# A change to a kernel

A Trainium2 kernel in raw Bass. Each change is traced through the code before it is run; then its result is given, and at the end why.

## The inputs

From the reference program:

~~~python
D_MODEL = 2048
BATCH = 1
SEQ = 256
DEPTH = 2
DEC_BATCH = 1
DEC_SEQ = 64
PAST_LEN = 512
CHUNK = 64
QBLOCK = 128
HEAD_DIM = 64
MIX_WIDTH = D_MODEL
GROUP_WIDTH = MIX_WIDTH // 4
A_HEADS = GROUP_WIDTH // HEAD_DIM
A_KV_HEADS = 2
A_WINDOW = 128
A_WIN_CHUNKS = A_WINDOW // CHUNK
B_HEADS = 4
B_QK_DIM = 64
B_V_DIM = GROUP_WIDTH // B_HEADS
C_HEADS = 8
C_Q_RANK = 384
C_KV_RANK = 128
C_NOPE = 64
C_ROPE = 32
C_V_DIM = GROUP_WIDTH // C_HEADS
ROPE_THETA = 10000.0
D_HEADS = 8
D_HEAD_DIM = GROUP_WIDTH // D_HEADS
D_FF = 4 * D_MODEL
PLE_DIM = 256
NORM_EPS = 1e-6
NEG = -1e30
IN_SPLITS = (A_HEADS * HEAD_DIM, A_KV_HEADS * HEAD_DIM, A_KV_HEADS * HEAD_DIM,
             B_HEADS * 2 * B_QK_DIM, B_HEADS * 2 * B_QK_DIM, B_HEADS * B_V_DIM,
             C_Q_RANK, C_KV_RANK, C_ROPE,
             D_HEADS * D_HEAD_DIM, D_HEADS * D_HEAD_DIM, D_HEADS * D_HEAD_DIM, D_HEADS)
IN_WIDTH = sum(IN_SPLITS)
kernel_name = 'hybrid_stream_encoder_step'
~~~

The reference program's inputs, by name, type and shape:

~~~text
x_prompt: float32 [1, 256, 2048]
x_sample: float32 [1, 64, 2048]
p_prompt: float32 [2, 1, 256, 256]
p_sample: float32 [2, 1, 64, 256]
cache_a_k: float32 [2, 1, 128, 2, 64]
cache_a_v: float32 [2, 1, 128, 2, 64]
cache_b_k: float32 [2, 1, 512, 4, 2, 64]
cache_b_v: float32 [2, 1, 512, 4, 128]
cache_c_kv: float32 [2, 1, 512, 128]
cache_c_krope: float32 [2, 1, 512, 32]
cache_d_k: float32 [2, 1, 512, 8, 64]
cache_d_v: float32 [2, 1, 512, 8, 64]
cache_d_logf: float32 [2, 1, 512, 8]
g_mix: float32 [2, 2048]
w_in: float32 [2, 2048, 4392]
a_gq: float32 [2, 64]
a_gk: float32 [2, 64]
a_sinks: float32 [2, 8]
b_gq: float32 [2, 64]
b_gk: float32 [2, 64]
b_lq1: float32 [2, 64]
b_lk1: float32 [2, 64]
b_lq2: float32 [2, 64]
b_lk2: float32 [2, 64]
b_gout: float32 [2, 128]
c_gcq: float32 [2, 384]
c_wq_up: float32 [2, 384, 768]
c_gckv: float32 [2, 128]
c_wkv_up: float32 [2, 128, 1024]
c_gqn: float32 [2, 64]
c_gkn: float32 [2, 64]
c_gqr: float32 [2, 32]
c_gkr: float32 [2, 32]
d_gq: float32 [2, 64]
d_gk: float32 [2, 64]
d_bf: float32 [2, 8]
w_out: float32 [2, 2048, 2048]
g_mlp: float32 [2, 2048]
w_up: float32 [2, 2048, 8192]
w_down: float32 [2, 8192, 2048]
g_ple: float32 [2, 2048]
w_ple: float32 [2, 256, 2048]
w_ple_gate: float32 [2, 2048, 2048]
~~~

## The kernel

This version passes the check below. Parts that the changes do not touch are left out, as marked.

~~~python
import concourse.bass as bass
from concourse import mybir
from contextlib import ExitStack
DM, SEQ, DSEQ, PAST, DEPTH = 2048, 256, 64, 512, 2
TOK = SEQ + DSEQ
CHUNK, WINDOW = 64, 128
HD = 64
ROPE, CQR, CKVR = 32, 384, 128
FF, PLE = 8192, 256
EPS = 1e-6
NEG = -1e30
KB = DM // 128
UK = 2
XW = 256 + 128
RING = 4
FG = FF // DM
W_A, W_B, W_C, W_D = 0, 768, 2304, 2848
CEXT, DEXT = HD + ROPE, HD + 2
KEYS = PAST + DSEQ
ALLK = KEYS + SEQ
T_ID, T_TRI, T_NDA, T_NDB, T_MC, T_MD, T_NDS, T_COS, T_SIN, T_END = (
# ... lines 22 to 25 left out
VOFF, _n = {}, 0
for _name, _w in VECS:
    VOFF[_name] = _n
    _n += _w
VW = _n
GROUPS = "AABBCCDD"
MAPS = 4
def items_of(group):
    return [((0, 1), 0, 128), ((2, 3), 128, 128)] if group == "B" else [((m,), m * HD, HD) for m in range(MAPS)]
ITEMS = [(j, maps, col, w) for j, g in enumerate(GROUPS) for maps, col, w in items_of(g)]
N_ITEMS = len(ITEMS)
N_MAPS = MAPS * len(GROUPS)
def build(nc, I, O):
# ... lines 39 to 42 left out
    with ctx:
        f32r = mybir.dt.float32r
        top = [nc.sbuf_base + (-nc.sbuf_base) % 64]
        def sb(name, shape, dtype=f32, at=None):
            words = 1
            for n in shape[1:]:
                words *= n
            if at is None:
                at = top[0]
                top[0] += 4 * (words + (-words) % 8)
            return nc.alloc_sbuf_tensor_at(name, shape, dtype, offset=at)
        def sem(name):
            return ctx.enter_context(nc.semaphore(name))
        at = top[0]
        x = sb("x", [128, KB, TOK])
        proj_b = sb("proj_b", [128, 3, 1536], at=at)
        early = top[0]
# ... lines 60 to 62 left out
        xw = sb("xw", [128, KB, XW], f32r, early)
        xv = sb("xv", [128, KB, 256], f32r, early + 4 * KB * XW)
        kext = sb("kext", [128, 7, MAPS, CEXT])
# ... lines 66 to 71 stand in the diff
        at = top[0]
        kT = sb("kT", [128, MAPS, ALLK])
        qT = sb("qT", [128, MAPS, TOK])
        vtok = sb("vtok", [128, 7, 256])
        prob = sb("prob", [128, 4, 960])
        probT = sb("probT", [128, 704])
        xhi = sb("xhi", [128, KB, TOK], f32r, at)
        xlo = sb("xlo", [128, KB, TOK], f32r, at + 4 * KB * TOK)
        assert at + 8 * KB * TOK <= top[0]
# ... lines 81 to 87 stand in the diff
        ones = sb("ones", [128, 128])
        eps = sb("eps", [128, 1])
        at = top[0]
        arena = sb("arena", [128, KB * TOK])
        hlo = sb("hlo", [128, KB, TOK], f32r, at)
        proj_d = arena[:, 0:3 * 1544].rearrange("p (t n) -> p t n", t=3)
        plout = arena[:, :].rearrange("p (b n) -> p b n", b=KB)
        otok = sb("otok", [128, 3, 256])
        otmp = sb("otmp", [128, 3, 256])
        flog = sb("flog", [128, 7, 8])
        fcum = sb("fcum", [128, 7, 8])
        fsm = sb("fsm", [128, 8, 24])
# ... lines 100 to 112 left out
        at = top[0]
        proj_ac = sb("proj_ac", [128, 3, 768], at=at)
# ... lines 115 to 122 left out
        sq = prob[:, :, :].rearrange("p a b -> p (a b)")
        ps = ctx.enter_context(nc.psum_tensor("ps", [128, 8, 512], f32))
        psf = ps[:, :, :].rearrange("p b n -> p (b n)")
        ident = table[:, T_ID:T_ID + 128]
        tri = table[:, T_TRI:T_TRI + 128]
        cos = table[:, T_COS:T_COS + 48].rearrange("p (t n) -> p t n", t=3)
        sin = table[:, T_SIN:T_SIN + 48].rearrange("p (t n) -> p t n", t=3)
        def proj(g):
            return proj_ac if g in "AC" else proj_b if g == "B" else proj_d
        def v(name):
            w = dict(VECS)[name]
            return vec[:, VOFF[name]:VOFF[name] + w]
        raw_loaded = [sem(f"raw_loaded{i}") for i in range(RING)]
        unit_used = sem("unit_used")
# ... lines 137 to 139 left out
        wout_added = sem("wout_added")
# ... lines 141 to 155 left out
        proj_copied = sem("proj_copied")
        sq_ready = sem("sq_ready")
        ssq_ready = sem("ssq_ready")
        root_ready = sem("root_ready")
        group_ready = sem("group_ready")
        prep_full = sem("prep_full")
        prep_copied = [sem("prep_copied_act"), sem("prep_copied_dve")]
        ext_ready = sem("ext_ready")
        lat_full = sem("lat_full")
        lat_copied = [sem("lat_copied_act"), sem("lat_copied_dve")]
        fz_ready = sem("fz_ready")
        fz_act = sem("fz_act")
        flog_ready = sem("flog_ready")
        fcum_full = sem("fcum_full")
# ... lines 170 to 180 left out
        job_out = sem("job_out")
        oT_full = sem("oT_full")
        hid_copied = sem("hid_copied")
        mix_loaded = sem("mix_loaded")
        vec_loaded = sem("vec_loaded")
        kc_loaded = sem("kc_loaded")
        vc_loaded = sem("vc_loaded")
        fc_loaded = sem("fc_loaded")
# ... lines 189 to 205 left out
        UNITS, TAIL0 = 408, 108
# ... lines 207 to 218 left out
        CHUNK_AT = {c[0]: c for cs in WIN.values() for c in cs}
        GROUP_OF = {c[0]: g for g, cs in WIN.items() for c in cs}
        N_WIN = len(CHUNK_AT)
        DONE_A, DONE_B, DONE_D, DONE_C = 2, 5, 9, 11
        FILL = {0: {"prep": 7, "copied": 1, "T0": 9, "T1": 7, "T2": 10, "V2": 1, "T3": 9, "V3": 1, "out": 3},
                1: {"prep": 3, "copied": 1, "T0": 8, "T1": 11, "V1": 1, "T2": 10, "V2": 1, "T3": 9, "V3": 1, "out": 3},
                2: {"prep": 8, "copied": 1, "S0": 3, "T0": 12, "V0": 2, "T1": 10, "out": 8},
                3: {"prep": 10, "copied": 1, "S0": 5, "T0": 12, "T1": 14, "V1": 2, "out": 8}}
# ... lines 227 to 234 stand in the diff
            return [(no, u, t) for no, units, _, _, _ in WIN[g] for u in range(units) for t in range(3)]
        AT, OUT_AT = {}, {}
        STREAM = [(no, u) for no, u, t in pieces("A") if t == 0]
        N_UP = len(STREAM)
        N_WU = sum(c[1] for c in CHUNK_AT.values())
        _todo = pieces("B") + pieces("D") + pieces("C")
        for _j, _places in FILL.items():
# ... lines 242 to 245 left out
        assert not _todo and len(STREAM) == N_WU
        for _round, _jobs in enumerate(((4, 5), (6, 7))):
# ... lines 248 to 255 stand in the diff
                    _n += _w
            assert _n == KB * _parts
        assert len(STREAM) == TAIL0
        POS = {unit: i for i, unit in enumerate(STREAM)}
# ... lines 260 to 265 left out
        USED, _n = {}, N_UP
        for _j in range(len(GROUPS)):
# ... lines 268 to 274 stand in the diff
        KEYS_AT = {j: USED[j - 1, "PREP"] + RING if j else RING for j in range(len(GROUPS))}
# ... lines 276 to 284 left out
        NORM = {n: i for i, n in enumerate(["A", "B", "O2", "O3", "C", "L4", "L5", "D"])}
        N_NORM = len(NORM)
# ... lines 287 to 300 left out
        KEXTENT = {"A": HD, "B": HD, "C": CEXT, "D": DEXT}
# ... lines 302 to 306 left out
            return psf[:, (q % 2) * 1024:(q % 2) * 1024 + 960]
# ... lines 308 to 315 stand in the diff
            return cached_keys(g) + DSEQ
        def kdT(j):
            return kT[0:KEXTENT[GROUPS[j]], :, :]
        def kext_of(g):
            w = KEXTENT[g]
            return kext[:, :, :, :].rearrange("p a b c -> p (a b c)")[:, 0:7 * MAPS * w].rearrange(
                "p (t m c) -> p t m c", t=7, m=MAPS)
        def qext_of(g):
            w = KEXTENT[g]
            return qext[:, :, :, :].rearrange("p a b c -> p (a b c)")[:, 0:3 * MAPS * w].rearrange(
                "p (t m c) -> p t m c", t=3, m=MAPS)
# ... lines 327 to 338 left out
        def cached_key_src(j, m, t):
            g = GROUPS[j]
            return kcache[:, t, m * HD:(m + 1) * HD] if g in "AB" else kext_of(g)[:, t, m, :]
# ... lines 342 to 348 stand in the diff
            if g == "A":
# ... lines 350 to 352 left out
        def _(sp):
            def hold(s, value):
                sp.wait_ge(s, value)
                sp.sem_inc(sp_passed, 1)
            def load(l, q4, u, dst_cols, src, tail=False):
# ... lines 358 to 360 left out
                else:
                    sp.wait_ge(unit_used, l * UNITS + 4 * q4 + u + 1)
# ... lines 363 to 515 left out
            def hold(s, value):
                pool.wait_ge(s, value)
                pool.sem_inc(pool_passed, 1)
# ... lines 519 to 545 left out
        KC = [1, 2, 3, 4, 6, 6, 7, 8]
        VC = [1, 2, 3, 4, 4, 4, 5, 6]
        @block.tensor
        def _(pe):
            mm = nc.tensor.matmul
            def hold(s, value):
                pe.wait_ge(s, value)
                pe.sem_inc(pe_passed, 1)
# ... lines 554 to 618 left out
            def w_out_block(l, r, b, part):
# ... lines 620 to 627 left out
                at = POS[f"out{r}", b // per_unit]
# ... lines 629 to 643 left out
            def prep(l, j):
                g = GROUPS[j] if j != "lat" else None
                for i, (what, m) in enumerate(PREP[j]):
# ... lines 647 to 650 left out
                    if what in ("q", "cq", "kn", "ckvn"):
# ... lines 652 to 659 left out
                        tr(ps[0:w, b, s:s + DSEQ], src(2)[0:DSEQ, :]).then_inc(prep_full, 1)
                    else:
                        for t in range(3 if g == "A" else 0, 4):
# ... lines 663 to 680 stand in the diff
                    else:
                        last.then_inc(unit_used, 3)
# ... lines 683 to 698 stand in the diff
                S, K, km = scores(q), KEXTENT[g], (0 if g == "A" else m)
# ... lines 700 to 731 left out
            def weigh_values(l, it):
                j, maps, col, w = ITEMS[it]
# ... lines 734 to 746 left out
            def attention(l, j):
# ... lines 748 to 756 left out
                for i, it in enumerate(its):
                    following = ITEMS[it + 1][1] if it + 1 in its else ()
                    fill(l, j, f"S{i}")
# ... lines 760 to 765 stand in the diff
                        for m in following:
# ... lines 767 to 786 left out
            for k in range(KB):
# ... lines 788 to 791 left out
                tr(ps[:, k % 8, 256:TOK], arena[0:DSEQ, k * 128:(k + 1) * 128]).then_inc(x_full, 1)
            pe.sem_inc(unit_used, RING)
            with pe.Fori(0, DEPTH) as l:
                hold(half_free, l * CHUNKS + 2)
                for no, u, t in pieces("A"):
                    w_in_piece(l, no, u, t)
                    if (no, u, t) == (0, 7, 2):
                        hold(acc_ready, l * 3 + 1)
                        for tile in range(3):
                            last = mm(ps[:, 3, tile:tile + 1], acc[:, tile * 128:(tile + 1) * 128], ones[:, 0:1],
# ... lines 802 to 831 stand in the diff
                    if g in "AB":
                        hold(kc_loaded, 16 * (l * KC[-1] + KC[j]))
# ... lines 834 to 882 left out
        def norm_views(name):
# ... lines 884 to 889 left out
            if name[0] == "L":
                return [(kext[:, :, :, 0:HD], 7, MAPS, HD, 0), (qext[:, :, :, 0:HD], 3, MAPS, HD, 28),
                        (qext[:, :, :, HD:CEXT], 3, MAPS, ROPE, 40)]
            return [(otok[:, :, :].rearrange("p t (h d) -> p t h d", d=128), 3, 2, 128, 0)]
# ... lines 894 to 900 stand in the diff
            if what == "cq":
                return cqT[:, m * TOK:(m + 1) * TOK], ps[:, b, 0:TOK]
# ... lines 903 to 906 left out
            K = KEXTENT[GROUPS[j]]
# ... lines 908 to 916 left out
        def _(act):
            A = nc.scalar.activation
            def halves(l, units):
                for n in units:
                    s = n % RING
                    _, _, nk, ncol, _ = CHUNK_AT[STREAM[n][0]]
                    act.wait_ge(raw_loaded[s], 16 * (l * SLOT + n // RING + 1))
                    act.wait_ge(unit_used, l * UNITS + n + 1)
                    A(whi[:, s, 0:nk * ncol], ring[:, s, 0:nk * ncol], ACT.Copy).then_inc(hi_ready, 1)
            def gain_pass(l):
                halves(l, (0,))
                act.wait_ge(half_free, l * CHUNKS + 2)
                for b in range(KB):
                    A(xw[:, b, 0:TOK], x[:, b, :], ACT.Copy, scale=gains[:, 0, b:b + 1]).then_inc(gained, 1)
                    if b in (2, 5, 8):
                        halves(l, (b // 3 + 1,))
            def upper_halves(l, n, slots=range(RING)):
                for s in slots:
                    act.wait_ge(raw_loaded[s], 16 * (l * SLOT + n + 1))
                    act.wait_ge(unit_used, l * UNITS + RING * n + s + 1)
                    A(whi[:, s, :], ring[:, s, :], ACT.Copy).then_inc(hi_ready, 1)
# ... lines 938 to 940 left out
                    A(t1[:, b % 2, :], t0[:, b % 2, :], ACT.Sigmoid).then_inc(sig_ready, 1)
# ... lines 942 to 954 stand in the diff
                    spans[w] = (min(lo, o), max(hi, o + t * h))
# ... lines 956 to 961 stand in the diff
                    act.wait_ge(prep_full, l * N_PREP + prep_no(j, i) + 1)
                    dst, src = prep_target(j, what, m, i % 4)
                    A(dst, src, ACT.Copy).then_inc(prep_copied[0], 1)
# ... lines 965 to 979 left out
            def attention(l, j):
                its = [i for i, it in enumerate(ITEMS) if it[0] == j]
                halves(l, HALVES.get((j, "copied"), ()))
                exps(l, j, its[0], ITEMS[its[0]][1])
# ... lines 984 to 989 stand in the diff
                    halves(l, HALVES.get((j, f"T{i}"), ()))
# ... lines 991 to 998 left out
                        exps(l, j, it + 1, following)
# ... lines 1000 to 1005 stand in the diff
                halves(l, HALVES.get((j, "out"), ()))
                if j == len(GROUPS) - 1:
                    upper_halves(l, TAIL0 // RING, (0, 1))
                for fb in range(2):
                    act.wait_ge(oT_full, l * 16 + 2 * j + fb + 1)
                    dst = hhi if GROUPS[j] == "D" else hid
                    A(dst[:, 2 * j + fb, :], ps[:, 4 - fb, 0:TOK], ACT.Copy).then_inc(hid_copied, 1)
            act.wait_ge(cleared, 1)
            with act.Fori(0, DEPTH) as l:
# ... lines 1015 to 1019 left out
                act.wait_ge(proj_copied, l * N_WIN + DONE_A)
                norm(l, "A")
                for j, g in enumerate(GROUPS):
                    if j == 2:
                        act.wait_ge(lam_in, l + 1)
                        A(lam[:, 2:4], lam[:, 0:2], ACT.Exp).then_inc(lam_exp, 1)
                        act.wait_ge(proj_copied, l * N_WIN + DONE_B)
                        norm(l, "B", HALVES[2, "prep"][0:1])
                        halves(l, HALVES[2, "prep"][1:])
                    if j == 4:
# ... lines 1030 to 1055 stand in the diff
                    attention(l, j)
# ... lines 1057 to 1073 left out
        def _(dve):
# ... lines 1075 to 1077 left out
            def done(ins):
                count[0] += 1
                ins.then_inc(step, 1)
                dve.wait_ge(step, here[0] + count[0])
            here = [None]
            def mul(out, a, b):
                return V.tensor_tensor(out, a, b, ALU.mult)
            def add(out, a, b):
                return V.tensor_tensor(out, a, b, ALU.add)
# ... lines 1087 to 1117 left out
            def copy_chunk(l, no):
                _, units, nk, ncol, c0 = CHUNK_AT[no]
# ... lines 1120 to 1124 left out
                for t in range(3):
                    if t < 2:
                        dve.wait_ge(proj_full, l * 2 * N_WIN + 2 * no + t + 1)
                    else:
                        dve.wait_ge(unit_used, l * UNITS + POS[no, units - 1] + 1 + RING)
# ... lines 1130 to 1135 left out
                V.scalar_tensor_tensor(out=dst[0:DSEQ, :], in0=src[DSEQ:128, :], scalar=rtok[0:DSEQ, 2:3], in1=dst[0:DSEQ, :],
                                       op0=ALU.mult, op1=ALU.add).then_inc(proj_copied, 1)
            def filled(l, j, place):
# ... lines 1139 to 1141 left out
                for r, b, part in OUT_AT.get((j, place), []):
# ... lines 1143 to 1146 left out
                    if b % OUT_UNIT[r] < OUT_UNIT[r] - 1:
                        dve.wait_ge(wout_full, l * KB // 2 + b // 2 + 1)
# ... lines 1149 to 1167 stand in the diff
                return proj(g)[:, :, a:b].rearrange("p t (h d) -> p t h d", d=d)
            def rope(x1, x2, c, s, a, b):
                mul(a, x2, s)
                done(mul(b, x1, s))
                mul(x1, x1, c)
# ... lines 1173 to 1178 stand in the diff
                    dve.wait_ge(prep_full, l * N_PREP + prep_no(j, i) + 1)
                    dst, src = prep_target(j, what, m, i % 4)
                    V.tensor_copy(dst, src).then_inc(prep_copied[1], 1)
            def bias_and_max(l, j, maps):
                g, hh = GROUPS[j], j % 2
                for m in maps:
# ... lines 1185 to 1203 left out
                    if g == "A":
                        sink = v("a_sinks")[:, q:q + 1].broadcast_to([128, 3])
                        done(V.tensor_tensor(mx[:, q, :], mx[:, q, :], sink, ALU.max))
                        V.tensor_tensor(es[:, q, :], sink, mx[:, q, :], ALU.subtract).then_inc(sink_ready, 1)
                    V.tensor_scalar(sm[:, q, :], mx[:, q, :], -scale_of(g), None, ALU.mult).then_inc(shift_ready, 1)
            def attention(l, j):
                g, hh = GROUPS[j], j % 2
# ... lines 1211 to 1216 stand in the diff
                    following = ITEMS[it + 1][1] if it + 1 in its else ()
# ... lines 1218 to 1237 left out
                        dve.wait_ge(out_ready, l * N_ITEMS + it)
# ... lines 1239 to 1244 stand in the diff
                    o = ps[:, 4, 0:3 * w].rearrange("p (t d) -> p t d", t=3)
# ... lines 1246 to 1251 left out
                    else:
                        done(last)
                        V.tensor_copy(otmp[:, 0, 0:1], otok[:, 0, 0:1]).then_inc(out_copied, 1)
                    filled(l, j, f"V{i}")
                if g == "B":
                    norm(l, f"O{j}")
                    gain(otok[:, :, :].rearrange("p t (h d) -> p t h d", d=128), v("b_gout"), 3, 2, 128).then_inc(job_out, 1)
                else:
                    V.tensor_copy(otmp[:, 0, 1:2], otok[:, 0, 0:1]).then_inc(job_out, 1)
# ... lines 1261 to 1283 left out
            with dve.Fori(0, DEPTH) as l:
# ... lines 1285 to 1299 left out
                gain(heads("A", 512, 640), v("a_gk"), 3, 2, HD).then_inc(group_ready, 1)
                for j, g in enumerate(GROUPS):
                    if j == 2:
# ... lines 1303 to 1307 left out
                        gain(heads("B", 512, 1024), v("b_gk"), 3, 8, HD).then_inc(group_ready, 1)
                    if j == 4:
# ... lines 1310 to 1314 left out
                        a = otmp[:, 0, 0:48].rearrange("p (t n) -> p t n", t=3)
                        b = otmp[:, 0, 48:96].rearrange("p (t n) -> p t n", t=3)
# ... lines 1317 to 1400 stand in the diff
                    prep(l, j)
# ... lines 1402 to 1405 left out
                dve.wait_ge(stored["D"], 16 * N_STORED["D"] * (l + 1))
# ... lines 1407 to 1417 left out
                with dve.Fori(0, FG) as g:
# ... lines 1419 to 1423 left out
                    for c in range(4):
                        for m in range(4):
                            block_done(l, MLP0 + 64 * g + 8 * c, 4 + 8 * g + c, m)
                            ins = V.scalar_tensor_tensor(out=t0[:, m % 2, :], in0=ps[:, 4 * (c % 2) + m, 0:TOK], scalar=0.0,
# ... lines 1428 to 1508 left out
    for tile, first in enumerate((0, 128, PAST)):
# ... lines 1510 to 1519 left out
    arrays, I, O = {}, {}, {}
# ... lines 1521 to 1523 left out
        I[name] = nc.dram_tensor(f"in_{name}", a.shape, mybir.dt.from_np(a.dtype), kind="ExternalInput").ap()
# ... lines 1525 to 1529 left out
~~~

## The check

Each version is built for the chip and then run in the instruction-level simulator with its race detector on. The run must end, and the outputs must be finite and agree with the reference within bounds. A version can fail by a data race, a semaphore race, a deadlock, NaN or inf, wrong values, a read of memory that it has not written, or a refusal by the build. The simulator fills memory that was never written with NaN and refuses most reads of bytes that still belong to an earlier tile.

## Change 1, to the kernel above

~~~diff
--- before.py
+++ after.py
@@ -66,6 +66,8 @@
         qext = sb("qext", [128, 3, MAPS, CEXT])
         cqT = sb("cqT", [128, 3 * TOK + 64])
         ckvT = sb("ckvT", [128, ALLK])
+        vtok5 = sb("vtok5", [128, 7, 256])
+        assert top[0] <= early + 4 * KB * (XW + 256)
         top[0] = early + 4 * KB * (XW + 256)
         kcache = sb("kcache", [128, 4, 256])
         wlo = sb("wlo", [128, RING, 1024], f32r, top[0] - 4 * RING * 1024)
@@ -81,7 +83,9 @@
         at = top[0]
         ring = sb("ring", [128, RING, 1024])
         rlo = sb("rlo", [128, RING, 1024], f32r, at)
+        at = top[0]
         whi = sb("whi", [128, RING, 1024], f32r)
+        ahead = sb("ahead", [128, 3072], at=at)
         table = sb("table", [128, T_END])
         vec = sb("vec", [128, VW])
         gains = sb("gains", [128, 3, KB])
@@ -227,8 +231,9 @@
         OUT_K = [(0, 8), (8, 12)]
         OUT_PARTS = (2, 1)
         OUT_UNIT = (1, 2)
-        OUT_FILL = {4: {"norm": 4, "lat": 8, "T0": 1, "T1": 1, "T2": 1, "T3": 1},
-                    5: {"lat": 8, "copied": 1, "T0": 2, "T1": 2, "T2": 2, "T3": 1},
+        LAT_AT = {(4, "lat"): 0, (4, "T0"): 1}
+        OUT_FILL = {4: {"norm": 4, "lat": 6, "T0": 2, "T1": 2, "T2": 2, "T3": 2},
+                    5: {"copied": 2, "T0": 3, "T1": 3, "T2": 3, "T3": 3},
                     6: {"norm": 4, "prep": 1, "T0": 1, "T1": 1, "T2": 1, "T3": 1},
                     7: {"prep": 1, "T0": 2, "T1": 2, "T2": 1, "T3": 1}}
         def pieces(g):
@@ -248,8 +253,8 @@
             _n, _parts = 0, OUT_PARTS[_round]
             for _j in _jobs:
                 for _place, _w in OUT_FILL[_j].items():
-                    if _place == "lat":
-                        STREAM += [("lat", 4 * (_j - 4) + i) for i in range(4)]
+                    if (_j, _place) in LAT_AT:
+                        STREAM += [("lat", 4 * LAT_AT[_j, _place] + i) for i in range(4)]
                     OUT_AT[_j, _place] = [(_round, (_n + i) // _parts, (_n + i) % _parts) for i in range(_w)]
                     STREAM += [(f"out{r}", b // OUT_UNIT[r]) for r, b, part in OUT_AT[_j, _place]
                                if part == 0 and b % OUT_UNIT[r] == 0]
@@ -268,7 +273,7 @@
             for _place in ("norm", "lat", "prep", "PREP", "copied", "S0", "T0", "V0", "S1", "T1", "V1",
                            "T2", "V2", "T3", "V3", "PV", "out", "OT"):
                 _n += sum(t == 2 for no, u, t in AT.get((_j, _place), []))
-                _n += 4 * (_place == "lat" and _j in (4, 5))
+                _n += 4 * ((_j, _place) in LAT_AT)
                 _n += sum(part == OUT_PARTS[r] - 1 and b % OUT_UNIT[r] == OUT_UNIT[r] - 1
                           for r, b, part in OUT_AT.get((_j, _place), []))
                 USED[_j, _place] = _n
@@ -308,8 +313,11 @@
         def transposed(it):
             b = 2 * (ITEMS[it][1][-1] % 2)
             return ps[:, b, :], ps[:, b + 1, :]
-        def lat_bank(i):
-            return (3 + i) % 5
+        def lat_bank(hh, i):
+            return 5 + i % 3 if hh else (3 + i) % 5
+        def latent_values(hh):
+            return vtok5 if hh else vtok
+        CUM = ps[:, 0, 0:56]
         def cached_keys(g):
             return WINDOW if g == "A" else PAST
         def samples(g):
@@ -342,7 +350,7 @@
         def values(j, col, w, t):
             g, hh = GROUPS[j], j % 2
             if g == "C":
-                return vtok[:, t, col:col + w]
+                return latent_values(hh)[:, t, col:col + w]
             if t < 4:
                 return vtok[:, t, 0:HD] if g == "A" else vtok[:, t, col:col + w]
             tile = {4: 2, 5: 0, 6: 1}[t]
@@ -663,18 +671,18 @@
                             src = kcache[:, t, 0:CKVR] if what == "ckvc" else cached_key_src(j, m, t)
                             last = tr(ps[0:src.shape[1], b, t * 128:(t + 1) * 128], src)
                         last.then_inc(prep_full, 1)
-            def latents(l, j):
-                hh = j - 4
+            def latents(l, hh):
                 hold(pad_cleared, l + 1)
                 a, d = prep_waits(l, "lat", len(PREP["lat"]))
                 hold(prep_copied[0], a)
                 hold(prep_copied[1], d)
                 if hh:
-                    hold(hid_copied, l * 16 + 2 * j)
+                    hold(wout_added, l * 2 * KB + OUT_AT[4, "T0"][0][1])
+                first = 5 * hh
                 w = [unit(l, POS["lat", 4 * hh + k])[:, 0:MAPS * CEXT] for k in range(3)]
                 for t in range(3):
                     for k in range(3):
-                        last = mm(ps[:, t, 0:MAPS * CEXT], cqT[:, k * TOK + t * 128:k * TOK + t * 128 + 128],
+                        last = mm(ps[:, first + t, 0:MAPS * CEXT], cqT[:, k * TOK + t * 128:k * TOK + t * 128 + 128],
                                   w[k], start=(k == 0), stop=(k == 2))
                     if t < 2:
                         last.then_inc(lat_full, 1)
@@ -683,16 +691,37 @@
                 wk = unit(l, POS["lat", 4 * hh + 3])[:, 0:512]
                 for i in range(7):
                     off = i * 128 if i < 5 else KEYS + (i - 5) * 128
-                    if i in (2, 3, 4):
-                        hold(lat_copied[1], l * 12 + 6 * hh + i - 1)
-                    if i == 5:
-                        hold(lat_copied[0], l * 8 + 4 * hh + 1)
-                    if i == 6:
-                        hold(lat_copied[1], l * 12 + 6 * hh + 4)
-                    last = mm(ps[:, lat_bank(i), :], ckvT[:, off:off + 128], wk, start=True, stop=True)
+                    if hh:
+                        if i < 3:
+                            hold(lat_copied[1], l * 12 + 6 + i + 1)
+                        elif i % 2:
+                            hold(lat_copied[0], l * 8 + 4 + (i - 3) // 2 + 1)
+                        else:
+                            hold(lat_copied[1], l * 12 + 6 + 3 + (i - 4) // 2 + 1)
+                    else:
+                        if i in (2, 3, 4):
+                            hold(lat_copied[1], l * 12 + i - 1)
+                        if i == 5:
+                            hold(lat_copied[0], l * 8 + 1)
+                        if i == 6:
+                            hold(lat_copied[1], l * 12 + 4)
+                    last = mm(ps[:, lat_bank(hh, i), :], ckvT[:, off:off + 128], wk, start=True, stop=True)
                     if i < 6:
                         last.then_inc(lat_full, 1)
                 last.then_inc(unit_used, 1)
+                if hh:
+                    hold(lat_copied[0], l * 8 + 8)
+                    hold(lat_copied[1], l * 12 + 12)
+            def cumulate(l):
+                hold(flog_ready, l + 1)
+                hold(fc_loaded, 16 * (l + 1))
+                for tiles in ([0, 1, 2, 3, 4], [5, 6]):
+                    for n, t in enumerate(tiles):
+                        rows = DSEQ if t == 4 else 128
+                        for e in tiles[:n]:
+                            mm(CUM[:, t * 8:(t + 1) * 8], ones[:, :], flog[:, e, :], start=(e == tiles[0]), stop=False)
+                        last = mm(CUM[:, t * 8:(t + 1) * 8], tri[0:rows, :], flog[0:rows, t, :], start=(n == 0), stop=True)
+                last.then_inc(fcum_full, 1)
             def score_map(l, q):
                 j, m = q // MAPS, q % MAPS
                 g = GROUPS[j]
@@ -760,6 +789,10 @@
                     if g == "B":
                         for m in following[0:1]:
                             score_map(l, j * MAPS + m)
+                    if (j, i) == (4, 0):
+                        latents(l, 1)
+                    if (j, i) == (5, 3):
+                        cumulate(l)
                     fill(l, j, f"T{i}")
                     transpose_probs(l, it)
                     if g != "B":
@@ -802,30 +835,19 @@
                                       start=True, stop=True)
                         last.then_inc(rms_summed, 1)
                 for j, g in enumerate(GROUPS):
-                    if j in (5, 6):
-                        hold(hid_copied, l * 16 + 2 * j)
                     if j == 4:
                         fill(l, j, "norm")
                         hold(hid_copied, l * 16 + 2 * j)
                         hold(group_ready, l * 4 + 3)
                         hold(kc_loaded, 16 * (l * KC[-1] + KC[4]))
                         prep(l, "lat")
-                    if g == "C":
-                        latents(l, j)
+                        latents(l, 0)
                         fill(l, j, "lat")
                     if j == 6:
+                        hold(hid_copied, l * 16 + 2 * j)
                         fill(l, j, "norm")
-                        hold(flog_ready, l + 1)
-                        hold(fc_loaded, 16 * (l + 1))
-                        for tiles in ([0, 1, 2, 3, 4], [5, 6]):
-                            for n, t in enumerate(tiles):
-                                rows = DSEQ if t == 4 else 128
-                                for e in tiles[:n]:
-                                    mm(ps[:, 0, t * 8:(t + 1) * 8], ones[:, :], flog[:, e, :], start=(e == tiles[0]), stop=False)
-                                last = mm(ps[:, 0, t * 8:(t + 1) * 8], tri[0:rows, :], flog[0:rows, t, :], start=(n == 0), stop=True)
-                        last.then_inc(fcum_full, 1)
                     fill(l, j, "prep")
-                    if j in (1, 2, 3):
+                    if j in (1, 2, 3, 5):
                         hold(hid_copied, l * 16 + 2 * j)
                     if j == 7:
                         hold(split_ready, l * 36 + 2)
@@ -894,7 +916,7 @@
         def sq_views(name):
             out, at = [], 0
             for _, t, h, w, _ in norm_views(name):
-                out.append(sq[:, at:at + t * h * w].rearrange("p (t h d) -> p t h d", t=t, h=h))
+                out.append((ahead if name in ("L5", "D") else sq)[:, at:at + t * h * w].rearrange("p (t h d) -> p t h d", t=t, h=h))
                 at += t * h * w
             return out
         def prep_target(j, what, m, b):
@@ -942,13 +964,12 @@
             def rms_root(l, n, src, dst):
                 act.wait_ge(rms_summed, l * N_RMS + n + 1)
                 A(dst, src, ACT.Sqrt, bias=eps[:, 0:1], scale=1.0 / DM).then_inc(rms_ready, 1)
-            def norm(l, name, beside=()):
-                n = l * N_NORM + NORM[name] + 1
+            def norm_squares(name):
                 for (src, t, h, w, _), dst in zip(norm_views(name), sq_views(name)):
                     last = A(dst, src, ACT.Square)
                 last.then_inc(sq_ready, 1)
-                halves(l, beside)
-                act.wait_ge(ssq_ready, n)
+            def norm_root(l, name):
+                act.wait_ge(ssq_ready, l * N_NORM + NORM[name] + 1)
                 spans = {}
                 for _, t, h, w, o in norm_views(name):
                     lo, hi = spans.get(w, (o, o))
@@ -956,6 +977,34 @@
                 for w, (lo, hi) in spans.items():
                     last = A(root[:, lo:hi], ssq[:, lo:hi], ACT.Sqrt, bias=eps[:, 0:1], scale=1.0 / w)
                 last.then_inc(root_ready, 1)
+            def norm(l, name, beside=()):
+                norm_squares(name)
+                halves(l, beside)
+                norm_root(l, name)
+            def latent_copies(l, hh):
+                for i in range(0, 7, 2):
+                    if i < 6:
+                        act.wait_ge(lat_full, l * 16 + 8 * hh + 2 + i + 1)
+                    else:
+                        act.wait_ge(unit_used, l * UNITS + POS["lat", 4 * hh + 3] + 1 + RING)
+                    src = ps[:, lat_bank(hh, i), :].rearrange("p (m d) -> p m d", m=MAPS)
+                    A(kext[:, i, :, 0:HD], src[:, :, 0:HD], ACT.Copy)
+                    A(latent_values(hh)[:, i, :].rearrange("p (m d) -> p m d", m=MAPS), src[:, :, HD:128], ACT.Copy)\
+                        .then_inc(lat_copied[0], 1)
+                act.wait_ge(lat_copied[1], l * 12 + 6 * hh + 6)
+                act.wait_ge(lat_copied[0], l * 8 + 4 * hh + 4)
+            def ahead_of(l, j, i):
+                if (j, i) == (4, 0):
+                    norm_root(l, "L5")
+                if (j, i) == (4, 1):
+                    act.wait_ge(fz_ready, 2 * l + 1)
+                    A(fsm[:, 2, :], fsm[:, 1, :], ACT.Exp, scale=-1.0).then_inc(fz_act, 1)
+                if (j, i) == (4, 2):
+                    norm_squares("D")
+                if (j, i) == (5, 0):
+                    act.wait_ge(fz_ready, 2 * l + 2)
+                    A(fsm[:, 5, :], fsm[:, 3, :], ACT.Ln).then_inc(fz_act, 1)
+                    norm_root(l, "D")
             def prep(l, j):
                 for i in range(0, len(PREP[j]), 2):
                     what, m = PREP[j][i]
@@ -984,6 +1033,9 @@
                 nb = cached_keys(GROUPS[j]) // 128
                 for i, it in enumerate(its):
                     following = ITEMS[it + 1][1] if it + 1 in its else ()
+                    if (j, i) == (4, 0):
+                        latent_copies(l, 1)
+                        norm_squares("L5")
                     halves(l, HALVES.get((j, f"S{i}"), ()))
                     if GROUPS[j] == "B":
                         exps(l, j, it + 1, following[0:1])
@@ -1000,6 +1052,7 @@
                     halves(l, HALVES.get((j, f"V{i}"), ()))
                     if GROUPS[j] == "B":
                         exps(l, j, it + 1, following[1:2])
+                    ahead_of(l, j, i)
                 if GROUPS[j] == "B":
                     act.wait_ge(out_copied, l * N_ITEMS + its[-1] + 1)
                     norm(l, f"O{j}")
@@ -1030,26 +1083,8 @@
                         act.wait_ge(proj_copied, l * N_WIN + DONE_C)
                         norm(l, "C")
                         prep(l, "lat")
-                    if g == "C":
-                        hh = j - 4
-                        for i in range(0, 7, 2):
-                            if i < 6:
-                                act.wait_ge(lat_full, l * 16 + 8 * hh + 2 + i + 1)
-                            else:
-                                act.wait_ge(unit_used, l * UNITS + POS["lat", 4 * hh + 3] + 1 + RING)
-                            src = ps[:, lat_bank(i), :].rearrange("p (m d) -> p m d", m=MAPS)
-                            A(kext[:, i, :, 0:HD], src[:, :, 0:HD], ACT.Copy)
-                            A(vtok[:, i, :].rearrange("p (m d) -> p m d", m=MAPS), src[:, :, HD:128], ACT.Copy)\
-                                .then_inc(lat_copied[0], 1)
-                        act.wait_ge(lat_copied[1], l * 12 + 6 * hh + 6)
-                        act.wait_ge(lat_copied[0], l * 8 + 4 * hh + 4)
-                        norm(l, f"L{j}")
-                    if j == 6:
-                        act.wait_ge(fz_ready, 2 * l + 1)
-                        A(fsm[:, 2, :], fsm[:, 1, :], ACT.Exp, scale=-1.0).then_inc(fz_act, 1)
-                        norm(l, "D")
-                        act.wait_ge(fz_ready, 2 * l + 2)
-                        A(fsm[:, 5, :], fsm[:, 3, :], ACT.Ln).then_inc(fz_act, 1)
+                        latent_copies(l, 0)
+                        norm(l, "L4")
                     if j in (0, 1, 3):
                         halves(l, HALVES[j, "prep"])
                     prep(l, j)
@@ -1149,19 +1184,22 @@
                     else:
                         dve.wait_ge(unit_used, l * UNITS + POS[f"out{r}", b // OUT_UNIT[r]] + 1 + RING)
                     add(x[:, b, :], ps[:, out_bank(b), 0:TOK], x[:, b, :]).then_inc(wout_added, 1)
-            def norm(l, name):
-                n = l * N_NORM + NORM[name] + 1
-                dve.wait_ge(sq_ready, n)
+            def norm_sums(l, name):
+                dve.wait_ge(sq_ready, l * N_NORM + NORM[name] + 1)
                 for (_, t, h, w, o), s in zip(norm_views(name), sq_views(name)):
                     last = V.tensor_reduce(ssq[:, o:o + t * h], s, X, ALU.add)
                 last.then_inc(ssq_ready, 1)
+            def norm_scale(l, name):
                 tot = sum(t * h for _, t, h, _, _ in norm_views(name))
-                dve.wait_ge(root_ready, n)
+                dve.wait_ge(root_ready, l * N_NORM + NORM[name] + 1)
                 done(V.reciprocal(rstd[:, 0:tot], root[:, 0:tot]))
                 for view, t, h, w, o in norm_views(name):
                     r = rstd[:, o:o + t * h].rearrange("p (t h) -> p t h", t=t).unsqueeze(3).broadcast_to([128, t, h, w])
                     last = mul(view, view, r)
                 done(last)
+            def norm(l, name):
+                norm_sums(l, name)
+                norm_scale(l, name)
             def gain(view, g, t, h, w):
                 return mul(view, view, g.unsqueeze(1).unsqueeze(1).broadcast_to([128, t, h, w]))
             def heads(g, a, b, d=HD):
@@ -1173,6 +1211,105 @@
                 done(mul(x2, x2, c))
                 V.tensor_tensor(x1, x1, a, ALU.subtract)
                 return add(x2, x2, b)
+            def latent_copies(l, hh):
+                for t in range(3):
+                    if t < 2:
+                        dve.wait_ge(lat_full, l * 16 + 8 * hh + t + 1)
+                    else:
+                        dve.wait_ge(unit_used, l * UNITS + POS["lat", 4 * hh + 2] + 1 + RING)
+                    V.tensor_copy(qext[:, t, :, :], ps[:, 5 * hh + t, 0:MAPS * CEXT].rearrange("p (m d) -> p m d", m=MAPS))\
+                        .then_inc(lat_copied[1], 1)
+                for i in (1, 3, 5):
+                    dve.wait_ge(lat_full, l * 16 + 8 * hh + 2 + i + 1)
+                    src = ps[:, lat_bank(hh, i), :].rearrange("p (m d) -> p m d", m=MAPS)
+                    V.tensor_copy(kext[:, i, :, 0:HD], src[:, :, 0:HD])
+                    V.tensor_copy(latent_values(hh)[:, i, :].rearrange("p (m d) -> p m d", m=MAPS), src[:, :, HD:128])\
+                        .then_inc(lat_copied[1], 1)
+            def latent_gains():
+                gain(kext[:, :, :, 0:HD], v("c_gkn"), 7, MAPS, HD)
+                done(gain(qext[:, :, :, :], vec[:, VOFF["c_gqn"]:VOFF["c_gqn"] + CEXT], 3, MAPS, CEXT))
+            def latent_keys(l, j):
+                a = otmp[:, 0, 0:192].rearrange("p (t m n) -> p t m n", t=3, m=MAPS)
+                b = otmp[:, 1, 0:192].rearrange("p (t m n) -> p t m n", t=3, m=MAPS)
+                c4 = cos.unsqueeze(2).broadcast_to([128, 3, MAPS, 16])
+                s4 = sin.unsqueeze(2).broadcast_to([128, 3, MAPS, 16])
+                rope(qext[:, :, :, HD:HD + 16], qext[:, :, :, HD + 16:CEXT], c4, s4, a, b)
+                dve.wait_ge(kc_loaded, 16 * (l * KC[-1] + KC[4]))
+                V.tensor_copy(kext[:, 0:4, :, HD:CEXT],
+                              kcache[:, 0:4, CKVR:CKVR + ROPE].unsqueeze(2).broadcast_to([128, 4, MAPS, ROPE]))
+                V.tensor_copy(kext[:, 4:5, :, HD:CEXT],
+                              proj_ac[:, 2:3, 512:544].unsqueeze(2).broadcast_to([128, 1, MAPS, ROPE]))
+                V.tensor_copy(kext[:, 5:7, :, HD:CEXT],
+                              proj_ac[:, 0:2, 512:544].unsqueeze(2).broadcast_to([128, 2, MAPS, ROPE]))\
+                    .then_inc(ext_ready, 1)
+            def forget_rows():
+                return [fsm[:, i, :] for i in range(7)]
+            def forget_input(l):
+                z, az, e, u, d, ln, r = forget_rows()
+                dve.wait_ge(proj_copied, l * N_WIN + DONE_D)
+                done(add(z.rearrange("p (t h) -> p t h", t=3), proj_d[:, :, 1536:1544],
+                         v("d_bf").unsqueeze(1).broadcast_to([128, 3, 8])))
+                done(V.tensor_scalar(az, z, -1.0, None, ALU.mult))
+                V.tensor_tensor(az, az, z, ALU.max).then_inc(fz_ready, 1)
+            def forget_log_input(l):
+                z, az, e, u, d, ln, r = forget_rows()
+                dve.wait_ge(fz_act, 2 * l + 1)
+                done(V.tensor_scalar(u, e, 1.0, None, ALU.add))
+                V.tensor_scalar(d, u, 1.0, 1e-30, ALU.subtract, ALU.add).then_inc(fz_ready, 1)
+            def forget_log(l):
+                z, az, e, u, d, ln, r = forget_rows()
+                dve.wait_ge(fz_act, 2 * l + 2)
+                done(V.reciprocal(r, d))
+                done(V.tensor_scalar(ln, ln, 1e-30, None, ALU.add))
+                done(mul(r, r, ln))
+                done(mul(r, r, e))
+                zt, rt = z.rearrange("p (t h) -> p t h", t=3), r.rearrange("p (t h) -> p t h", t=3)
+                for o, i, n in ((5, 0, 2), (4, 2, 1)):
+                    last = V.scalar_tensor_tensor(out=flog[:, o:o + n, :], in0=zt[:, i:i + n, :], scalar=0.0,
+                                                  in1=rt[:, i:i + n, :], op0=ALU.min, op1=ALU.subtract)
+                last.then_inc(flog_ready, 1)
+            def forget_keys(l, j):
+                hh = j % 2
+                K, Q = kext_of("D"), qext_of("D")
+                dve.wait_ge(kc_loaded, 16 * (l * KC[-1] + KC[j]))
+                sel = slice(hh * 4, hh * 4 + 4)
+                V.tensor_copy(K[:, 0:4, :, 0:HD], kcache[:, :, :].rearrange("p t (m d) -> p t m d", m=MAPS))
+                nk = proj_d[:, :, 512 + hh * 256:768 + hh * 256].rearrange("p t (m d) -> p t m d", m=MAPS)
+                nq = proj_d[:, :, hh * 256:(hh + 1) * 256].rearrange("p t (m d) -> p t m d", m=MAPS)
+                V.tensor_copy(K[:, 4:5, :, 0:HD], nk[:, 2:3, :, :])
+                V.tensor_copy(K[:, 5:7, :, 0:HD], nk[:, 0:2, :, :])
+                V.tensor_copy(Q[:, :, :, 0:HD], nq)
+                V.tensor_scalar(K[:, :, :, HD], fcum[:, :, sel], -(HD ** 0.5), None, ALU.mult)
+                V.memset(K[:, :, :, HD + 1], 1.0)
+                V.memset(Q[:, :, :, HD], 1.0)
+                V.tensor_scalar(Q[:, 0:2, :, HD + 1], fcum[:, 5:7, sel], HD ** 0.5, None, ALU.mult)
+                V.tensor_scalar(Q[:, 2:3, :, HD + 1], fcum[:, 4:5, sel], HD ** 0.5, None, ALU.mult)\
+                    .then_inc(ext_ready, 1)
+            def ahead_of(l, j, i):
+                if (j, i) == (4, 0):
+                    norm_sums(l, "L5")
+                if (j, i) == (4, 1):
+                    forget_input(l)
+                    norm_scale(l, "L5")
+                if (j, i) == (4, 2):
+                    latent_gains()
+                if (j, i) == (4, 3):
+                    latent_keys(l, 5)
+                if (j, i) == (5, 0):
+                    forget_log_input(l)
+                    norm_sums(l, "D")
+                if (j, i) == (5, 1):
+                    norm_scale(l, "D")
+                if (j, i) == (5, 2):
+                    forget_log(l)
+                    gain(heads("D", 0, 512), v("d_gq"), 3, 8, HD)
+                if (j, i) == (5, 3):
+                    dve.wait_ge(fcum_full, l + 1)
+                    V.tensor_copy(fcum[:, :, :], CUM.rearrange("p (t h) -> p t h", t=7))
+                    gain(heads("D", 512, 1024), v("d_gk"), 3, 8, HD).then_inc(group_ready, 1)
+                    dve.wait_ge(group_ready, 4 * l + 4)
+                if (j, i) == (6, 3):
+                    forget_keys(l, 7)
             def prep(l, j):
                 for i in range(1, len(PREP[j]), 2):
                     what, m = PREP[j][i]
@@ -1211,6 +1348,8 @@
                 its = [i for i, it in enumerate(ITEMS) if it[0] == j]
                 filled(l, j, "copied")
                 bias_and_max(l, j, ITEMS[its[0]][1])
+                if j == 4:
+                    latent_copies(l, 1)
                 for i, it in enumerate(its):
                     _, maps, col, w = ITEMS[it]
                     q = j * MAPS + maps[0]
@@ -1239,6 +1378,7 @@
                     V.tensor_copy(probT[:, 0:384], transposed(it)[0][:, 0:384]).then_inc(probT_copied[1], 1)
                     filled(l, j, f"T{i}")
                     bias_and_max(l, j, following[1:2] if g == "B" else following)
+                    ahead_of(l, j, i)
                     dve.wait_ge(out_ready, l * N_ITEMS + it + 1)
                     if it == its[0] and j:
                         dve.wait_ge(oT_full, l * 16 + 2 * j)
@@ -1317,84 +1457,14 @@
                         rope(proj_ac[:, :, 512:528], proj_ac[:, :, 528:544], cos, sin, a, b).then_inc(group_ready, 1)
                         prep(l, "lat")
                         filled(l, j, "norm")
-                    if g == "C":
-                        hh = j - 4
-                        for t in range(3):
-                            if t < 2:
-                                dve.wait_ge(lat_full, l * 16 + 8 * hh + t + 1)
-                            else:
-                                dve.wait_ge(unit_used, l * UNITS + POS["lat", 4 * hh + 2] + 1 + RING)
-                            V.tensor_copy(qext[:, t, :, :], ps[:, t, 0:MAPS * CEXT].rearrange("p (m d) -> p m d", m=MAPS))\
-                                .then_inc(lat_copied[1], 1)
-                        for i in (1, 3, 5):
-                            dve.wait_ge(lat_full, l * 16 + 8 * hh + 2 + i + 1)
-                            src = ps[:, lat_bank(i), :].rearrange("p (m d) -> p m d", m=MAPS)
-                            V.tensor_copy(kext[:, i, :, 0:HD], src[:, :, 0:HD])
-                            V.tensor_copy(vtok[:, i, :].rearrange("p (m d) -> p m d", m=MAPS), src[:, :, HD:128])\
-                                .then_inc(lat_copied[1], 1)
-                        norm(l, f"L{j}")
-                        gain(kext[:, :, :, 0:HD], v("c_gkn"), 7, MAPS, HD)
-                        done(gain(qext[:, :, :, :], vec[:, VOFF["c_gqn"]:VOFF["c_gqn"] + CEXT], 3, MAPS, CEXT))
-                        a = otmp[:, 0, 0:192].rearrange("p (t m n) -> p t m n", t=3, m=MAPS)
-                        b = otmp[:, 1, 0:192].rearrange("p (t m n) -> p t m n", t=3, m=MAPS)
-                        c4 = cos.unsqueeze(2).broadcast_to([128, 3, MAPS, 16])
-                        s4 = sin.unsqueeze(2).broadcast_to([128, 3, MAPS, 16])
-                        rope(qext[:, :, :, HD:HD + 16], qext[:, :, :, HD + 16:CEXT], c4, s4, a, b)
-                        dve.wait_ge(kc_loaded, 16 * (l * KC[-1] + KC[4]))
-                        V.tensor_copy(kext[:, 0:4, :, HD:CEXT],
-                                      kcache[:, 0:4, CKVR:CKVR + ROPE].unsqueeze(2).broadcast_to([128, 4, MAPS, ROPE]))
-                        V.tensor_copy(kext[:, 4:5, :, HD:CEXT],
-                                      proj_ac[:, 2:3, 512:544].unsqueeze(2).broadcast_to([128, 1, MAPS, ROPE]))
-                        V.tensor_copy(kext[:, 5:7, :, HD:CEXT],
-                                      proj_ac[:, 0:2, 512:544].unsqueeze(2).broadcast_to([128, 2, MAPS, ROPE]))\
-                            .then_inc(ext_ready, 1)
+                        latent_copies(l, 0)
+                        norm(l, "L4")
+                        latent_gains()
+                        latent_keys(l, 4)
                         filled(l, j, "lat")
                     if j == 6:
-                        z, az, e, u, d, ln, r = (fsm[:, i, :] for i in range(7))
-                        dve.wait_ge(proj_copied, l * N_WIN + DONE_D)
-                        done(add(z.rearrange("p (t h) -> p t h", t=3), proj_d[:, :, 1536:1544],
-                                 v("d_bf").unsqueeze(1).broadcast_to([128, 3, 8])))
-                        done(V.tensor_scalar(az, z, -1.0, None, ALU.mult))
-                        V.tensor_tensor(az, az, z, ALU.max).then_inc(fz_ready, 1)
-                        norm(l, "D")
-                        dve.wait_ge(fz_act, 2 * l + 1)
-                        done(V.tensor_scalar(u, e, 1.0, None, ALU.add))
-                        V.tensor_scalar(d, u, 1.0, 1e-30, ALU.subtract, ALU.add).then_inc(fz_ready, 1)
-                        gain(heads("D", 0, 512), v("d_gq"), 3, 8, HD)
-                        dve.wait_ge(fz_act, 2 * l + 2)
-                        done(V.reciprocal(r, d))
-                        done(V.tensor_scalar(ln, ln, 1e-30, None, ALU.add))
-                        done(mul(r, r, ln))
-                        done(mul(r, r, e))
-                        zt, rt = z.rearrange("p (t h) -> p t h", t=3), r.rearrange("p (t h) -> p t h", t=3)
-                        for o, i, n in ((5, 0, 2), (4, 2, 1)):
-                            last = V.scalar_tensor_tensor(out=flog[:, o:o + n, :], in0=zt[:, i:i + n, :], scalar=0.0,
-                                                          in1=rt[:, i:i + n, :], op0=ALU.min, op1=ALU.subtract)
-                        last.then_inc(flog_ready, 1)
-                        gain(heads("D", 512, 1024), v("d_gk"), 3, 8, HD).then_inc(group_ready, 1)
+                        forget_keys(l, 6)
                         filled(l, j, "norm")
-                        dve.wait_ge(group_ready, 4 * l + 4)
-                        dve.wait_ge(fcum_full, l + 1)
-                        done(V.tensor_copy(fcum[:, :, :], ps[:, 0, 0:56].rearrange("p (t h) -> p t h", t=7)))
-                    if g == "D":
-                        hh = j % 2
-                        K, Q = kext_of("D"), qext_of("D")
-                        dve.wait_ge(kc_loaded, 16 * (l * KC[-1] + KC[j]))
-                        if hh:
-                            dve.wait_ge(job_out, l * 8 + j + 1)
-                        sel = slice(hh * 4, hh * 4 + 4)
-                        V.tensor_copy(K[:, 0:4, :, 0:HD], kcache[:, :, :].rearrange("p t (m d) -> p t m d", m=MAPS))
-                        nk = proj_d[:, :, 512 + hh * 256:768 + hh * 256].rearrange("p t (m d) -> p t m d", m=MAPS)
-                        nq = proj_d[:, :, hh * 256:(hh + 1) * 256].rearrange("p t (m d) -> p t m d", m=MAPS)
-                        V.tensor_copy(K[:, 4:5, :, 0:HD], nk[:, 2:3, :, :])
-                        V.tensor_copy(K[:, 5:7, :, 0:HD], nk[:, 0:2, :, :])
-                        V.tensor_copy(Q[:, :, :, 0:HD], nq)
-                        V.tensor_scalar(K[:, :, :, HD], fcum[:, :, sel], -(HD ** 0.5), None, ALU.mult)
-                        V.memset(K[:, :, :, HD + 1], 1.0)
-                        V.memset(Q[:, :, :, HD], 1.0)
-                        V.tensor_scalar(Q[:, 0:2, :, HD + 1], fcum[:, 5:7, sel], HD ** 0.5, None, ALU.mult)
-                        V.tensor_scalar(Q[:, 2:3, :, HD + 1], fcum[:, 4:5, sel], HD ** 0.5, None, ALU.mult)\
-                            .then_inc(ext_ready, 1)
                     if j == 7:
                         dve.wait_ge(stored["C"], 16 * N_STORED["C"] * (l + 1))
                         split_heads(l, 6)
~~~

### Trace

1. The hunks, in order.
- `vtok5` [128, 7, 256] is allocated behind `ckvT` in the early region, with an assert. `ahead` [128, 3072] is laid over `whi`.
- `LAT_AT`, `OUT_FILL`, `STREAM` and `USED`: the second latent group's four units move from job 5 to (4, "T0").
- `lat_bank(hh, i)`, `latent_values` and `CUM` (bank 0, columns 0:56) are added.
- PE: `latents(l, 1)` runs at item (4, 0) and `cumulate` at (5, 3). The `hid_copied` holds for jobs 5 and 6 move.
- `sq_views` puts L5 and D into `ahead`.
- ACT: `norm` is split, and `latent_copies` and `ahead_of` are added.
- DVE: the same split, with `forget_*`, `latent_keys` and `forget_keys` moved earlier. The `job_out` wait and the `done` around the `fcum` copy go away.

2. Space. The early region is 4·16·640 = 40960 B. kext is 10752, qext 4608, cqT 4096 and ckvT 3328, so 22784; with vtok5 (7168) the sum is 29952. Lines 60 to 62 are left out, but the assert checks that the tensors still end inside the region. `top[0]` is reset afterwards, and `ahead` (12288 B) fits in `whi` (16384 B) without moving `top`, so the total does not grow.

3. Does `vtok5` share live bytes? `wlo` begins at 40960 + 4096 − 16384 = 28672, and all of vtok5 lies under it. `wlo` also covers all of `kcache`, which `forget_keys(l, 7)` still reads at (6, 3). The `wlo` writers are not printed, but they cannot run before the kcache use ends, which is after job 5's last value product. `xv` also lies there. Its projection reads end before `proj_copied` reaches `DONE_C`, for which ACT waits before `norm(l, "C")`. Every vtok5 write also follows a `lat_full`, a `unit_used` or a DVE wait of the same kind. Closed on the printed lines.

4. `ahead` over `whi`. `halves` indexes `CHUNK_AT[STREAM[n][0]]`, so it handles only window units, none of them after job 3. The next use is `upper_halves(l, TAIL0 // RING, (0, 1))` in job 7. L5 needs 1792 + 768 + 384 = 2944 words. D needs 3·16·64 = 3072 if its views are the q and k heads that `gain` later scales, which fits exactly. ACT writes the D squares at (4, 2) after `norm_root(l, "L5")` waited for `ssq_ready`, so DVE has finished reading L5. The D sums finish before `norm_root(l, "D")`, long before job 7.

5. Stream counts. Round 0 is 4+6+2+2+2+2 = 18 in job 4 and 2+3+3+3+3 = 14 in job 5, so 32 = 16·2. At (4, "T0") `_n` is 10, so the first entry is (0, 5, 0) and the hold is `wout_added` ≥ 32l + 5. Blocks 0 to 4 are exactly those of "norm" and "lat", and no block is half accumulated there. `STREAM` puts the lat units ahead of T0's out units, and PE calls `latents` before `fill(l, j, f"T{i}")`. The order agrees.

6. Banks of `latents(l, 1)`. q tiles go to banks 5, 6, 7. For i = 0, 1, 2 the holds are `lat_copied[1]` ≥ 12l+7, +8, +9, the matching qext copies. i = 3 (bank 5) waits for `lat_copied[0]` ≥ 8l+5, the copy of i = 0. i = 4 (bank 6) waits for 12l+10, the copy of i = 1. i = 5 (bank 7) waits for 8l+6, i = 2. i = 6 (bank 5) waits for 12l+11, i = 3. Scores and transposes use banks 0 to 3, and values bank 4. The end holds 8l+8 and 12l+12 drain banks 5 to 7 before T0's out blocks. The Trainium skill (PSUM page) reports a collision when two engines meet in one bank and quadrant; here each reuse waits for its reader.

7. Can PE, ACT and DVE block each other at (4, 0)? PE issues job 4's first scores before `latents`. DVE runs `bias_and_max` and then `latent_copies(l, 1)`. ACT runs `exps` and then `latent_copies(l, 1)`. None needs a later step of another engine, so it closes.

8. kext and qext overwritten in job 4. They were last read by job 4's prep transposes. DVE writes only after scores issued behind them, and ACT after `lat_full` or `unit_used`. The skill (TensorE page) says matmuls complete in program order, so those signals cover the transposes. ACT squares L5 after waiting for both copy counts.

9. The ahead chain.
- L5: ACT squares (4, 0), DVE sums (4, 0), ACT root (4, 0), DVE scale (4, 1), gains with `done` (4, 2), keys (4, 3).
- Forget: DVE input (4, 1), ACT Exp (4, 1), DVE (5, 0), ACT Ln (5, 0), DVE log (5, 2).
- D: ACT squares (4, 2), DVE sums (5, 0), ACT root (5, 0), DVE scale (5, 1).
Each wait names a step at the same or an earlier item, and DVE's part precedes its wait for `out_ready`. The `NORM` order L5, D is kept, and `fz_ready` and `fz_act` still count two per layer. No cycle.

10. `cumulate` at (5, 3) writes bank 0. Item 3 has m = 3, so its scores and transposes are in banks 2 and 3. Bank 0 held item 2's transposes, whose copies the value product of item 2 needs; lines 734 to 746 are left out, but that product cannot be right without them. `flog_ready` comes from DVE at (5, 2), before anything PE does at (5, 3). Where the cache DMA for `fc_loaded` is issued is left out.

11. Is `fcum` safe without `done`? The skill (VectorE page) warns that the drain does not make a same-engine read-after-write safe. The copy is followed by the gain that increments `group_ready`, then `dve.wait_ge(group_ready, 4 * l + 4)`; VectorE is FIFO, so the copy has landed. `forget_keys(l, 6)` comes after. Its `ext_ready` also orders the CUM read before job 6 transposes into bank 0. How `here[0]` is set (with one `done` fewer per layer) is not printed.

12. kcache. `latent_keys(l, 5)` reads it at (4, 3), earlier than before, so a loader hold that covered the old job 5 read through `ext_ready` or a later point still covers it; the hold is left out. `forget_keys(l, 7)` waits for `kc_loaded` at KC[7] = 8, and its target K was read by job 6's prep, before the scores DVE has consumed. That also stands in for the removed `job_out` wait.

13. Weighing. The riskiest new access is bank 0 in `cumulate`, closed by item 2's value product on one side and by `ext_ready` after the DVE copy on the other. Next are banks 5 to 7 in `latents(l, 1)`, closed by the hold on `wout_added` and the per-tile holds. What remains lies in unseen lines: the `step` base and the loader's holds. No fault follows from the printed lines, so the forecast is a pass.

Verdict before the run: it passes the check (chance of passing: 77 in 100).

### Result

The version passed the check. It also gave the right result on a Trainium2 chip.

## Why change 1 passed

A near version failed with a data race:

~~~text
RaceCondition: Single-core race (core 0)
WRITE(hid_51) without proper synchronization with prior op READ(hid_51) which is PE instruction #2244, but this WRITE is only synchronized with PE instructions through #2238.
Prior Instruction I-5841 :  PE Matmult out=[dt.float32@ps_set+2560:[[4096, 128], [1, 320]]] in=[dt.float32@hid_51_set+3200:[[5120, 128], [1, 320]], dt.float32@ring_69_set+512:[[4096, 128], [1, 128]]] start_tensor_calc=False stop_tensor_calc=False tile_size=(128, 128) tile_position=(0, 0) 
[cut]
~~~

From that version to this one:

~~~diff
--- before.py
+++ after.py
@@ -845,7 +845,8 @@
                         fill(l, j, "lat")
                     if j == 6:
+                        hold(hid_copied, l * 16 + 2 * j)
                         fill(l, j, "norm")
                     fill(l, j, "prep")
-                    if j in (1, 2, 3, 5, 6):
+                    if j in (1, 2, 3, 5):
                         hold(hid_copied, l * 16 + 2 * j)
                     if j == 7:
~~~

The easiest place to break was the output projection ahead of job 6. The change deletes `if j in (5, 6): hold(hid_copied, l * 16 + 2 * j)`, which stood before everything PE did in those jobs. Its replacement for job 6 stands directly before `fill(l, j, "norm")`.

That fill issues round 1, whose `OUT_K` range is (8, 12): hid blocks 8 to 11. ACT writes blocks 10 and 11 at job 5's end with `A(dst[:, 2 * j + fb, :], ...).then_inc(hid_copied, 1)`. Two increments per job make 16l + 12 the value at which both have landed, exactly the hold at j = 6.

The near version kept job 6 in `if j in (1, 2, 3, 5, 6):`, behind the "norm" and "prep" fills. Its message shows a PE matmul reading hid at +3200; counted in elements this is 3200 / 320 = block 10, and +2560 in ps is bank 5. The write is likely ACT's copy of job 5's first block, ordered only after PE #2238 and not after the reader #2244. The rule is the message's: conflicting accesses need an ordering. The value 12 comes from the code. The near version on a chip: not run.

The trace in hindsight. The forecast was right, but the place where the near version broke was never tested: step 1 notes that the `hid_copied` holds "move" and no later step follows them, so step 13's list of riskiest accesses lacks hid. Steps 6, 10 and 11 carried the verdict on PSUM banks and `fcum`, and their numbers recount correctly.



Steps 2, 3, 4, 7, 10, 11 and 12 leaned on left-out lines, among them the early base, the `wlo` writers, D's `norm_views`, job 4's first scores, item 2's value product, the cache DMA for `fc_loaded`, the `step` base and the loader holds. The pass settles these doubts for the simulator, and the correct chip result shows no harm in that run.

To carry over. When a semaphore hold moves past work pulled earlier on the same engine, list every block that work reads and check that the hold for the last-written block still precedes its first read.
